# A change to a kernel

A Trainium2 kernel in raw Bass. Each change is traced through the code before it is run; then its result is given, and at the end why.

## The inputs

From the reference program:

~~~python
D_MODEL = 1024
BATCH = 1
SEQ = 1024
DEPTH = 1
DEC_BATCH = 8
DEC_SEQ = 1
PAST_LEN = 2048
PAGE_SIZE = 128
NSA_HEADS = 8
NSA_KV_HEADS = 2
NSA_GROUP = NSA_HEADS // NSA_KV_HEADS
HEAD_DIM = 64
ROPE_DIM = HEAD_DIM // 4
ROPE_THETA = 500000.0
CMP_BLOCK = 32
CMP_STRIDE = 16
SEL_BLOCK = 64
SEL_TOPN = 16
WINDOW = 512
Q_BLOCK = 128
FORCE_BONUS = 1000.0
N_NSA_ROWS = 4
DN_HEADS = 4
DN_HEAD_DIM = 128
DN_WIDTH = DN_HEADS * DN_HEAD_DIM
DN_CONV = 4
DN_CHUNK = 64
N_GROUPS = 4
EXPERTS_PER_GROUP = 8
N_EXPERTS = N_GROUPS * EXPERTS_PER_GROUP
TOP_K = 2
D_EXPERT = 512
MOE_BLOCK = 128
EPS = 1e-6
NSA_Q_COLS = NSA_HEADS * HEAD_DIM
NSA_KV_COLS = NSA_KV_HEADS * HEAD_DIM
SPLIT_SIZES = (NSA_Q_COLS,) + (NSA_KV_COLS,) * 6 + (NSA_HEADS * 3, 3 * DN_WIDTH, DN_HEADS, DN_HEADS, DN_WIDTH, D_MODEL, D_MODEL)
IN_COLS = sum(SPLIT_SIZES)
kernel_name = 'hybrid_nsa_gdn_hmoe_step'
~~~

The reference program's inputs, by name, type and shape:

~~~text
x_prompt: float32 [1, 1024, 1024]
x_sample: float32 [8, 1, 1024]
cache_nsa: float32 [1, 160, 128, 4, 2, 64]
page_table: int32 [8, 16]
state_win: float32 [1, 8, 512, 2, 2, 64]
state_dn_conv: float32 [1, 8, 3, 1536]
state_dn_S: float32 [1, 8, 4, 128, 128]
norm_mix: float32 [1, 1024]
w_in: float32 [1, 1024, 5408]
q_norm: float32 [1, 64]
k_norm: float32 [1, 3, 64]
cmp_pos: float32 [1, 2, 32, 64]
w_cmp: float32 [1, 2, 32, 64, 64]
dn_conv_w: float32 [1, 4, 1536]
dn_A_log: float32 [1, 4]
dn_dt_bias: float32 [1, 4]
dn_norm: float32 [1, 128]
w_proj_a: float32 [1, 512, 1024]
w_proj_b: float32 [1, 512, 1024]
w_out: float32 [1, 1024, 1024]
norm_ffn: float32 [1, 1024]
w_router_g: float32 [1, 1024, 4]
b_router_g: float32 [1, 4]
w_router_e: float32 [1, 1024, 32]
b_router_e: float32 [1, 32]
w_gate: float32 [1, 32, 1024, 512]
w_up: float32 [1, 32, 1024, 512]
w_down: float32 [1, 32, 512, 1024]
~~~

## The kernel

This version passes the check below. Parts that the changes do not touch are left out, as marked.

~~~python
from contextlib import ExitStack
import numpy as np
import concourse.bass as bass
from concourse import mybir
BF16 = mybir.dt.bfloat16
F32 = mybir.dt.float32
I32 = mybir.dt.int32
ALU = mybir.AluOpType
ACT = mybir.ActivationFunctionType
AX = mybir.AxisListType
P = 128
D = 1024
KD = D // P
TP = 1024
TS = 8
TT = TP + TS
NT = TP // P
# ... lines 18 to 21 left out
NH, NKV, HD = 8, 2, 64
ROT = 8
DH, DD = 4, 128
DW = DH * DD
NE, NG, EPG = 32, 4, 8
# ... lines 27 to 34 left out
MAXBLK = 53
# ... lines 36 to 39 left out
RAB, RZ, RW = 1304, 1312, 1824
def constants():
    cols, where, at = [], {}, 0
# ... lines 43 to 89 left out
CONST, WHERE = constants()
# ... lines 91 to 95 left out
    def at(self, name, offset, shape, dt=F32):
        self.n += 1
        return self.nc.alloc_sbuf_tensor_at(f"{name}_{self.n}", shape, dt, offset=offset)
# ... lines 99 to 110 left out
class Region:
    def __init__(self, L, start, end):
        self.L, self.start, self.end = L, start, end
    def __call__(self, name, shape, dt=F32):
        size = int(np.prod(shape[1:])) * (2 if dt == mybir.dt.bfloat16 else 4)
        r = self.L.at(name, self.start, shape, dt)
        self.start += (size + 31) // 32 * 32
        assert self.start <= self.end, (name, self.start, self.end)
        return r
BASE = 16512
A_HT = BASE
A_CONST = A_HT + KD * TT * 4
A_OB = A_CONST + ((CONST.shape[1] * 4 + 31) // 32) * 32
A_R = A_OB + DH * TT * 4
A_RS = A_R + NT * RW * 4
A_DN = A_RS + RW * 4
A_OA = A_DN + 12 * TT * 4
A_FREE = A_OA + DH * TT * 4
A_QT = A_DN
A_KT = A_QT + 4 * TT * 4
# ... lines 131 to 137 stand in the diff
class Steps:
    def __init__(self, engine, semaphore):
        self.engine, self.semaphore, self.n = engine, semaphore, 0
    def __call__(self, ins):
        self.n += 1
        ins.then_inc(self.semaphore, 1)
        self.engine.wait_ge(self.semaphore, self.n)
def block_project(nc, L, PS, C, constants_in, table, x_p, x_s, norm_gain, w_in, hT, R, Rs, dnT, state_conv, conv_w, A_log, dt_bias, q_norm, k_norm, state_win, ab_p, ab_s,
                  out_conv_p, out_conv_s, kv_p, kv_s, win_p, win_s):
    NC = 12
    NR = 4 + 3 * TS
    ctx = ExitStack()
    with ctx:
# ... lines 151 to 157 left out
        x_loaded = [sem(f"x_loaded{i}") for i in range(4)]
# ... lines 159 to 161 left out
        N = Region(L, A_DN, A_OA)
        x4, junk, xn, rms, rs, ng = (N(n, [P] + d) for n, d in (("x", [4, D]), ("junk", [D]), ("xn", [2, D]), ("rms", [16]), ("rs", [16]), ("norm_gain", [KD])))
        sizes = [P] * NT + [TS]
        HEAD = WHERE["ones"][0]
        w = [L.at("w0", A_OB, [P, KD, 512]), L.at("w1", A_OA, [P, KD, 512])]
        wv = w_in.rearrange("(k p) n -> p k n", p=P)
        F = Region(L, A_FREE, A_END - 512)
# ... lines 169 to 179 left out
        tail = L.at("conv_tail", A_RS, [P, NC * P])[32:43, :]
# ... lines 181 to 184 left out
        for c, (pieces, at) in enumerate(loads):
            width = sum(b - a for a, b in pieces)
            first.append(len(units))
            if at is not None:
                for t in (range(NT + 1) if c < 6 else (NT, *range(NT))):
                    n = P if t < NT else TS
                    dst = R[:, t, at:at + width] if t < NT else Rs[0:TS, at:at + width]
                    if at == 0:
                        dst = dst.rearrange("p (j g d) -> p g j d", g=NKV, d=HD)
                    units.append((c, n, width, None, t, dst))
# ... lines 195 to 205 left out
        Z = 6
# ... lines 207 to 212 left out
        norm_at = {first[Z] + 3 + k: range(4 * k, 4 * k + 4) for k in range(6)}
# ... lines 214 to 219 left out
        def _(sp):
# ... lines 221 to 227 left out
            def tile(t):
                if t >= 4:
                    sp.wait_ge(xn_ready, t - 3)
                src = x_p[0, t * P:(t + 1) * P, :] if t < NT else x_s[:, 0, :]
                sp.dma_start(x4[0:sizes[t], t % 4, :], src).then_inc(x_loaded[t % 4], 16)
# ... lines 233 to 261 left out
        def _(pe):
# ... lines 263 to 296 left out
            def turn(t):
# ... lines 298 to 301 left out
                for k in range(KD):
# ... lines 303 to 317 left out
            for i, (c, m_rows, n, m, t, _) in enumerate(units):
# ... lines 319 to 325 left out
                for k in range(KD):
# ... lines 327 to 334 left out
                    ins = nc.tensor.matmul(PS[i % 4][0:m_rows, 0:n], lhsT, rhs, start=(k == 0), stop=(k == KD - 1))
# ... lines 336 to 351 left out
        def _(act):
# ... lines 353 to 364 left out
            def square(t):
                n = sizes[t]
                act.wait_ge(x_loaded[t % 4], 16 * (t // 4 + 1))
# ... lines 368 to 372 left out
            for i, (c, m_rows, n, m, t, dst) in enumerate(units):
                act.wait_ge(mm_done, i + 1)
                s = PS[i % 4][0:m_rows, 0:n]
                if i in sample_units:
                    s, dst = PS[i % 4][:, 0:n], parts[:, 0:n]
# ... lines 378 to 381 left out
                nc.scalar.copy(dst, s).then_inc(act_copied, 1)
# ... lines 383 to 400 left out
        def _(pool):
            pool.wait_ge(head_loaded, 16)
            for t, n in enumerate(sizes):
                pool.wait_ge(squares_done, t + 1)
                pool.tensor_scalar(rms[0:n, t:t + 1], rms[0:n, t:t + 1], 1.0 / D, EPS, ALU.mult, ALU.add).then_inc(msq_done, 1)
# ... lines 406 to 551 left out
def block_delta(nc, L, PS, C, dnT, ab, S_out):
    ctx = ExitStack()
    with ctx:
# ... lines 555 to 564 left out
        t, u = Region(L, A_OA, A_END - 512), Region(L, A_OB, A_R)
# ... lines 566 to 568 left out
        Wb, Bf, X = (t(n, C4) for n in ("W", "B_first", "X"))
# ... lines 570 to 901 left out
def block_delta_sample(nc, L, PS, C, state_S, dnT, ab_s, Os, S_out):
    ctx = ExitStack()
    with ctx:
# ... lines 905 to 909 left out
        t = Region(L, A_OA, A_OS)
# ... lines 911 to 988 left out
def block_gate_compress(nc, L, PS, C, dnT, Os, R, Rs, dn_norm, obT, gates_p, gates_s, qT, kT, cmp_pos, w_cmp, cpos, kv_cmp):
    ctx = ExitStack()
    with ctx:
# ... lines 992 to 998 left out
        T = Region(L, A_FREE, A_OS)
# ... lines 1000 to 1131 left out
def load_pair_weights(nc, engine, w_cmp, W, loaded):
    for i in range(2):
        for t in range(2):
            for a in range(2):
                engine.dma_start(W[64 * t:64 * t + 64, i, :, a, :],
                                 w_cmp[i, 16 * a:16 * a + 16].rearrange("(q t) d e -> t d q e", t=2)[t]).then_inc(loaded, 16)
def block_cmp_norm(nc, L, PS, C, k_gain, n, B, kc, kcT, base, end, bank=0, values=None):
    ctx = ExitStack()
    with ctx:
        sem = L.signals.named(f"r{B}_")
        loaded, mean_done, r_done, k_ready, tp_done, copied, dve_step = map(sem, ("loaded", "mean", "r", "k_ready", "tp", "copied", "dve_step"))
        T = Region(L, base, end)
# ... lines 1144 to 1191 left out
def block_attend_prompt(nc, L, PS, C, qT, kT, kcT, kv_cmp, R, gates, oaT):
# ... lines 1193 to 1195 left out
    with ctx:
# ... lines 1197 to 1199 left out
        T = Region(L, A_MID - 2 * TT * 4, A_OA)
        T2 = Region(L, A_FREE, A_SMALL)
# ... lines 1202 to 1229 left out
        def at(i, branch, k):
            return (CMP, SEL + k * P, WINB + (k - window(i)) * P)[branch]
# ... lines 1232 to 1255 left out
        def _(pe):
            def score(u, k):
# ... lines 1258 to 1260 left out
                for piece in seg[k]:
# ... lines 1262 to 1264 left out
                    for part in piece:
# ... lines 1266 to 1347 left out
        def _(dve):
            step = Steps(dve, dve_step)
            def maxima(u, k):
# ... lines 1351 to 1354 left out
                for piece in seg[k]:
                    dve.wait_ge(s_done, n + 1)
                    for part in piece:
# ... lines 1358 to 1421 left out
        def _(act):
            def exps(u, k):
# ... lines 1424 to 1430 left out
                for piece in seg[k]:
                    job = 3 * u + max((3, 1, 2)[part[0]] for part in piece)
# ... lines 1433 to 1435 left out
                    for part in piece:
# ... lines 1437 to 1453 left out
def load_keys(queue, cache, pages, stage, key_loaded, s):
    for p in range(HP):
        n = HP * s + p
        page = queue.value_load(pages[0:1, n:n + 1], min_val=0, max_val=cache.shape[0] - 1)
        queue.dma_start(stage[s % 3][:, p], cache[bass.ds(page, 1), :, 0:3 * P].rearrange("a t (i c) -> (a t) i c", c=P)).then_inc(key_loaded[s % 3], 16)
class Values:
    def __init__(self, nc, L, cache, pages):
# ... lines 1461 to 1464 left out
        self.tail = L.at("v_tail", A_SMALL - 1024, [P, 2, P])
        self.stage = [L.at(f"v_stage{i}", A_DN + 12288 * i, [P, n, P]) for i, n in enumerate((14, 24, 24))]
        self.pairs = L.at("v_pairs", A_R + 8192, [P, 32, P])
        self.weights = L.at("v_weights", A_R, [P, 16, P])
        homes = ((self.early, 0), (self.pairs, 16), (self.weights, 48), (self.tail, 64), (self.stage[1], 66), (self.stage[2], 90), (self.stage[0], 114))
        self.home = {first + i: tile[:, i, :] for tile, first in homes for i in range(tile.shape[1])}
    def load(self, queue, loaded, first, end):
        for n in range(first, end):
            page = queue.value_load(self.pages[0:1, n:n + 1], min_val=0, max_val=self.cache.shape[0] - 1)
            queue.dma_start(self.home[n], self.cache[bass.ds(page, 1), :, 3 * P:4 * P].rearrange("a t c -> (a t) c")).then_inc(loaded[n // 64], 16)
def block_window_keys(nc, L, PS, C, state_win, page_table, qT, kT, gates_s, qbd, snew, g64, pages, sw, cache, stage, key_loaded):
    ctx = ExitStack()
    with ctx:
# ... lines 1478 to 1480 left out
        kw = L.at("w_k", A_R, [P, TS, WIN // P, P])
        kwT = L.at("w_kT", A_R + 16384, [P, TS, WIN])
# ... lines 1483 to 1534 left out
def block_cache_keys(nc, L, PS, C, cache, pages, w_cmp, cpos, qbd, kcs, vcs, stage, key_loaded, values):
    ctx = ExitStack()
    with ctx:
# ... lines 1538 to 1540 left out
        X_ = Region(L, A_R, A_RS)
        W = X_("k_w", [P, 2, 8, 2, 64])
        T2 = [X_(f"k_T2{i}", [P, 2, 2, 8, P]) for i in range(2)]
        T3 = [X_(f"k_T3{i}", [P, PAST]) for i in range(2)]
        Y = Region(L, A_DN + 36864, A_OA - 2080)
# ... lines 1546 to 1589 left out
        def _(act):
            load_pair_weights(nc, act, w_cmp, W, w_loaded)
# ... lines 1592 to 1611 left out
        def _(pe):
# ... lines 1613 to 1623 left out
            def compress(b, c):
# ... lines 1625 to 1633 left out
                for q in range(8):
                    ins = nc.tensor.matmul(PS[6][:, c * P:(c + 1) * P], W[:, i, q, :, :].rearrange("p a e -> p (a e)"), T2[b % 2][:, i, g, q, :],
# ... lines 1636 to 1667 left out
def load_gate_weights(queue, w_in, q, wg, g_loaded):
    wv = w_in.rearrange("(k p) n -> p k n", p=P)
    for i, at in enumerate((MA0, MB0)):
        queue.dma_start(wg[q % 3][:, :, i, :], wv[:, :, at + 256 * q:at + 256 * q + 256]).then_inc(g_loaded[q % 3], 16)
def block_attend_sample(nc, L, PS, C, values, state_win, kcsT, vcs, qbd, snew, g64, sw, Rs, oaT, w_in, wg, g_loaded, w_a, wa, wa_loaded):
    ctx = ExitStack()
    with ctx:
# ... lines 1675 to 1680 left out
        X = Region(L, A_R + 40960, A_R + 49152)
        ss = L.at("b_ss", A_R + 49152, [64, PAST + 1])
        PT = L.at("b_PT", A_DN + 7168, [P, NPAGE, 64])
        wT = L.at("b_wT", A_DN + 11264, [P, WIN // P, 64])
        vw = L.at("b_vw", A_R + 24576, [P, TS, WIN // P, P])
# ... lines 1686 to 1692 left out
        def _(sp):
# ... lines 1694 to 1698 left out
            load_gate_weights(sp, w_in, 0, wg, g_loaded)
# ... lines 1700 to 1812 left out
def block_merge(nc, L, PS, C, w_in, w_b, w_out, hT, oaT, obT, mixed, wg, g_loaded, wa, wa_loaded, wo, wo_loaded):
    ctx = ExitStack()
    with ctx:
        sem = L.signals.named("x_")
        wb_loaded, mm_done, sig_done, t_done, m_done = map(sem, ("wb_loaded", "mm", "sig", "t", "m"))
        wb = L.at("x_wb", A_DN, [P, 4, D])
        T = Region(L, A_R + 32768, A_R + 41856)
        sg = [T(f"x_sig{i}", [P, 2, 512]) for i in range(2)]
        units = [(m, t0, n) for m in range(KD) for t0, n in THIRDS]
        block = ctx.enter_context(nc.Block())
        @block.sync
        def _(sp):
            sp.dma_start(wb[:, :, :], w_b.rearrange("(j p) n -> p j n", p=P)).then_inc(wb_loaded, 16)
            for q in range(1, 4):
                if q >= 3:
                    sp.wait_ge(mm_done, 6 * (q - 2))
                load_gate_weights(sp, w_in, q, wg, g_loaded)
            for i in range(2):
                sp.wait_ge(mm_done, 6 * (i + 2))
                sp.dma_start(wo[i][:, :, :], w_out[512 * i:512 * i + 512].rearrange("(k p) n -> p k n", p=P)).then_inc(wo_loaded, 16)
        @block.tensor
        def _(pe):
            for u, (m, t0, n) in enumerate(units):
# ... lines 1836 to 1841 left out
                for i in range(2):
                    for k in range(KD):
                        ins = nc.tensor.matmul(PS[b + i][:, 0:n], wg[q % 3][:, k, i, c:c + P], hT[:, k, t0:t0 + n], start=(k == 0), stop=(k == KD - 1))
# ... lines 1845 to 1853 left out
                act.wait_ge(mm_done, u + 1)
                if u >= 2:
                    act.wait_ge(m_done, u - 1)
                for i in range(2):
                    nc.scalar.activation(sg[u % 2][:, i, 0:n], PS[4 * (u % 2) + i][:, 0:n], ACT.Sigmoid).then_inc(sig_done, 1)
        @block.vector
        def _(dve):
            for u, (m, t0, n) in enumerate(units):
                for i in range(2):
                    dve.wait_ge(sig_done, 2 * u + i + 1)
                    nc.vector.tensor_tensor(sg[u % 2][:, i, 0:n], sg[u % 2][:, i, 0:n], PS[4 * (u % 2) + 2 + i][:, 0:n], ALU.mult).then_inc(t_done, 1)
        @block.gpsimd
        def _(pool):
# ... lines 1867 to 1873 stand in the diff
        small_loaded, scaled, zeroed, zero_stored, mm_done, x1_done, sq_done, mean_done, r_done, xn_done, h2_done, tp_done, x1T_done, lg_done, lg_copied, summed = map(
            sem, ("small", "scaled", "zeroed", "zero_stored", "mm", "x1", "sq", "mean", "r", "xn", "h2", "tp", "x1T", "lg", "lg_copied", "summed"))
        x_loaded = [sem("x_loaded0"), sem("x_loaded1")]
        h2_stored = [sem("h2_stored0"), sem("h2_stored1")]
        x1_stored = [sem(f"x1_stored{i}") for i in range(3)]
        Y = Region(L, A_HT, A_CONST)
        x = Y("o_x", [P, 2, D])
        junk = Y("o_junk", [P, D])
# ... lines 1882 to 1895 stand in the diff
        def store(sp, t):
            n = tiles[t][1]
            sp.wait_ge(h2_done, t + 1)
            sp.dma_start(h2_rows[t * P:t * P + n, :], h2p[0:n, t % 2, :]).then_inc(h2_stored[t % 2], 16)
        @block.sync
        def _(sp):
            for t, n in tiles:
                if t >= 2:
                    sp.wait_ge(x1_done, t - 1)
                src = x_p[0, t * P:(t + 1) * P, :] if t < NT else x_s[:, 0, :]
                sp.dma_start(x[0:n, t % 2, :], src).then_inc(x_loaded[t % 2], 16)
                if t == 0:
                    sp.dma_start(gain[:, :], norm_ffn.unsqueeze(0).to_broadcast([P, D])).then_inc(small_loaded, 16)
                    sp.dma_start(gk[:, :], norm_ffn.rearrange("(k p) -> p k", p=P), allow_slow_non_contiguous=True).then_inc(small_loaded, 16)
                    sp.dma_start(wr[:, :, 0:NG], w_rg.rearrange("(k p) n -> p k n", p=P)).then_inc(small_loaded, 16)
                    sp.dma_start(wr[:, :, NG:NG + NE], w_re.rearrange("(k p) n -> p k n", p=P)).then_inc(small_loaded, 16)
                    sp.dma_start(bias[:, 0:NG], b_rg.unsqueeze(0).to_broadcast([P, NG])).then_inc(small_loaded, 16)
# ... lines 1913 to 1918 stand in the diff
            sp.wait_ge(zeroed, 1)
            sp.dma_start(h2_rows[TT:TT + 1, :], zrow[:, :]).then_inc(zero_stored, 16)
            sp.wait_ge(zero_stored, 16)
        @block.tensor
        def _(pe):
            def project(t, n):
                if t >= 2:
                    pe.wait_ge(x1_done, t - 1)
                for half in range(2):
                    for k in range(KD):
                        ins = nc.tensor.matmul(PS[2 * (t % 2) + half][0:n, :], mixed[k][:, t * P:t * P + n], wo[k // 4][:, k % 4, 512 * half:512 * half + 512], start=(k == 0), stop=(k == KD - 1))
                ins.then_inc(mm_done, 1)
            pe.wait_ge(wo_loaded, 32)
            project(0, P)
            for t, n in tiles:
# ... lines 1934 to 1938 left out
                for k in range(KD):
                    ins = nc.tensor.transpose(PS[4 + k // 4][:, (k % 4) * P:(k % 4) * P + n], x1[0:n, t % 3, k * P:(k + 1) * P], C["ident"][0:n, 0:n])
# ... lines 1941 to 1946 left out
                for k in range(KD):
                    ins = nc.tensor.matmul(PS[6 + t % 2][0:n, 0:NG + NE], x1T[:, t % 2, k, 0:n], wr[:, k, :], start=(k == 0), stop=(k == KD - 1))
                ins.then_inc(lg_done, 1)
        @block.vector
        def _(dve):
            nc.vector.memset(zrow[:, :], 0.0).then_inc(zeroed, 1)
            nc.vector.memset(logits[:, NT, :], 0.0).then_inc(zeroed, 1)
            dve.wait_ge(zeroed, 2)
            def copy_logits(t, n):
                dve.wait_ge(lg_done, t + 1)
                nc.vector.scalar_tensor_tensor(logits[0:n, t, :], PS[6 + t % 2][0:n, 0:NG + NE], r[0:n, t:t + 1], bias[0:n, :], ALU.mult, ALU.add).then_inc(lg_copied, 1)
            dve.wait_ge(small_loaded, 96)
            nc.vector.tensor_tensor(wr[:, :, :], wr[:, :, :], gk[:, :].unsqueeze(2).to_broadcast([P, KD, NG + NE]), ALU.mult).then_inc(scaled, 1)
            for t, n in tiles:
                dve.wait_ge(mm_done, t + 1)
                dve.wait_ge(x_loaded[t % 2], 16 * (t // 2 + 1))
# ... lines 1963 to 1966 left out
                for half in range(2):
                    s = slice(512 * half, 512 * half + 512)
                    ins = nc.vector.tensor_tensor(x1[0:n, t % 3, s], PS[2 * (t % 2) + half][0:n, :], x[0:n, t % 2, s], ALU.add)
# ... lines 1970 to 1973 left out
                nc.vector.tensor_scalar(h2[0:n, t % 2, :], x1[0:n, t % 3, :], r[0:n, t:t + 1], None, ALU.mult).then_inc(xn_done, 1)
# ... lines 1975 to 1978 left out
        def _(act):
            for t, n in tiles:
# ... lines 1981 to 1983 left out
                nc.scalar.activation(junk[0:n, :], x1[0:n, t % 3, :], ACT.Square, accum_out=ss[0:n, t:t + 1]).then_inc(sq_done, 1)
                act.dma_start(y_p[t * P:(t + 1) * P, :] if t < NT else y_s, x1[0:n, t % 3, :]).then_inc(x1_stored[t % 3], 16)
# ... lines 1986 to 1993 left out
        @block.gpsimd
        def _(pool):
            pool.wait_ge(small_loaded, 96)
            for t, n in tiles:
                pool.wait_ge(sq_done, t + 1)
                nc.gpsimd.tensor_scalar(mean[0:n, t:t + 1], ss[0:n, t:t + 1], 1.0 / D, EPS, ALU.mult, ALU.add).then_inc(mean_done, 1)
                pool.wait_ge(mean_done, t + 1)
                nc.gpsimd.tensor_tensor(r[0:n, t:t + 1], mean[0:n, t:t + 1], C["mhalf"][0:n, 0:1], ALU.pow).then_inc(r_done, 1)
                pool.wait_ge(xn_done, t + 1)
                if t >= 2:
                    pool.wait_ge(h2_stored[t % 2], 16 * (t // 2))
                nc.gpsimd.tensor_tensor(h2p[0:n, t % 2, :].rearrange("p (k r j) -> p k r j", k=KD // 2, r=2), by_row(h2[0:n, t % 2, :]), by_row(gain[0:n, :]),
                                        ALU.mult).then_inc(h2_done, 1)
# ... lines 2007 to 2022 stand in the diff
    ctx = ExitStack()
    with ctx:
# ... lines 2025 to 2031 stand in the diff
        mx, gi, den = N("mx", 1), N("gi", 1), N("den", 1)
        ga, gb = N("ga", NG), N("gb", NG)
        le, tmp, tmp2 = N("le", NE), N("tmp", NE), N("tmp2", NE)
        oh = [N("oh1", NE), N("oh2", NE)]
        m1, m2, ei = N("m1", 1), N("m2", 1), N("ei", 1)
        A = N("A", NE)
        before = Y("t_before", [P, NT1 + 1, NE])
        ex, w1 = N("ex", 1), N("w1", 1)
        count, over, end, end2, shift, eid128 = (Y("t_" + s, [P, NE]) for s in ("count", "over", "end", "end2", "shift", "eid128"))
        cmpb = Y("t_cmp", [P, NE, NTHR])
        eb = Y("t_eb", [P, MAXOVER, NE])
        ebs = Y("t_ebs", [P, MAXOVER])
        slotf, pos, base = N("slotf", 2), N("pos", 2), N("base", 2)
        iota, blk128 = Y("t_iota", [P, SLOTS]), Y("t_blk128", [P, MAXBLK])
        Z = Region(L, A_OB + 4096, A_R)
        hot, eq, val = Z("t_hot", [P, 2 * NT1, SLOTS]), Z("t_eq", [P, 2 * NT1, MAXBLK]), Y("t_val", [P, 2 * NT1, 2, MAXBLK])
# ... lines 2048 to 2051 left out
        def _(dve):
# ... lines 2053 to 2122 left out
                step(V.tensor_tensor(eq[:, r, :], blk128[:, :].unsqueeze(1).to_broadcast([P, m, MAXBLK]), basec[:, r].to_broadcast([P, m, MAXBLK]), ALU.is_equal))
                for c, x in enumerate((C["tok"], weight[:, :, :].rearrange("p t k -> p (t k)"))):
                    ins = V.tensor_tensor(val[:, r, c, :], eq[:, r, :], x[:, r].unsqueeze(2).to_broadcast([P, m, MAXBLK]), ALU.mult)
                ins.then_inc(hot_ready, 1)
            step(V.tensor_tensor(eb[:, :, :], cur[:, :].unsqueeze(1).to_broadcast([P, MAXOVER, NE]), C["blkid"][:, 0:MAXOVER].unsqueeze(2).to_broadcast([P, MAXOVER, NE]), ALU.is_le))
            step(V.tensor_reduce(ebs[:, :], eb[:, :, :], AX.X, ALU.add))
            V.tensor_scalar(blocks[0:1, NE:NE + MAXOVER], ebs[0:1, :], float(NE - 1), None, ALU.min)
            V.tensor_scalar(blocks[0:1, MAXBLK:MAXBLK + 1], cur[0:1, NE - 1:NE], float(NE), None, ALU.add)
            dve.wait_ge(table_done, 1)
            slot = slice(0, SLOTS)
            V.tensor_scalar(tokens[slot, 0:MAXBLK, 0], PS[3][slot, 0:MAXBLK], float(TT), None, ALU.add)
            step(V.tensor_scalar(far[slot, :], PS[3][slot, 0:MAXBLK], float(-TS), 4096.0, ALU.is_lt, ALU.mult))
            V.scalar_tensor_tensor(tokens[slot, 0:MAXBLK, 1], PS[3][slot, 0:MAXBLK], float(TS), far[slot, :], ALU.add, ALU.add)
# ... lines 2136 to 2144 stand in the diff
            nc.scalar.copy(iota[:, :], PS[2][:, 0:SLOTS]).then_inc(iota_ready, 1)
            act.wait_ge(exp_in, 1)
            nc.scalar.activation(ga[:, :, :], ga[:, :, :], ACT.Exp).then_inc(exp_done, 1)
            act.wait_ge(exp_in, 2)
            nc.scalar.activation(ex[:, :, :], ex[:, :, :], ACT.Exp).then_inc(exp_done, 1)
            act.wait_ge(weights_copied, 1)
            for j in range(3):
                nc.scalar.copy(slot_weight[SLOTS:P, :, j], slot_weight[32 * j:32 * j + 32, :, j])
        @block.tensor
        def _(pe):
            nc.tensor.matmul(PS[2][:, 0:P], C["ones"], C["strictT"], start=True, stop=True).then_inc(iota_done, 1)
            pe.wait_ge(a_ready, 1)
            cols = lambda x: x.rearrange("p t e -> p (t e)")
            nc.tensor.matmul(PS[0][:, 0:NE * NT1], C["strictT"], cols(A[:, :, :]), start=True, stop=False)
            nc.tensor.matmul(PS[0][:, 0:NE * NT1], C["ones"], cols(before[:, 0:NT1, :]), start=False, stop=True)
            nc.tensor.matmul(PS[1][:, 0:NE], C["ones"], before[:, NT1, :], start=True, stop=True).then_inc(rank_done, 1)
            for i in range(2 * NT1):
                n = P if i < 2 * NT else TS
                if i % (2 * NT1 // PARTS) == 0:
                    pe.wait_ge(hot_ready, i // (2 * NT1 // PARTS) + 1)
                ins = nc.tensor.matmul(PS[3][0:SLOTS, 0:2 * MAXBLK], hot[0:n, i, :], val[0:n, i, :, :].rearrange("p c b -> p (c b)"), start=(i == 0), stop=(i == 2 * NT1 - 1))
            ins.then_inc(table_done, 1)
def block_experts(nc, L, PS, C, weights, h2_rows, tokens, slot_weight, blocks, y_p, y_s):
# ... lines 2168 to 2174 stand in the diff
        T = Region(L, A_HT, A_CONST)
        x = [T(f"f_x{i}", [P, D]) for i in range(2)]
        xT = [T(f"f_xT{i}", [P, KD, SLOTS]) for i in range(2)]
        sg, a = T("f_sg", [P, 3, P]), T("f_a", [P, 3, P])
        aT = T("f_aT", [P, 3, P])
        out = [T(f"f_out{i}", [P, D]) for i in range(2)]
        gidx, sidx = (T(f"f_idx{i}", [P, 2, 2], I32) for i in range(2))
        NQ = 3 * P
        row = [slice(32 * t, 32 * t + 32) for t in range(4)]
        slot = slice(0, SLOTS)
        block = ctx.enter_context(nc.Block())
        def further(engine, each):
            n = engine.value_load(blocks[0:1, MAXBLK:MAXBLK + 1], min_val=NE, max_val=MAXBLK)
            with ExitStack() as open_tests:
                for b in range(NE, MAXBLK):
                    open_tests.enter_context(engine.If(n > b))
                    each(b)
        @block.sync
# ... lines 2193 to 2199 stand in the diff
                load(b, b % 3, b)
            def each(b):
                load(b, b % 3, sp.value_load(blocks[0:1, b:b + 1], min_val=0, max_val=NE - 1))
            further(sp, each)
        @block.gpsimd
        def _(pool):
            def gather(b):
                pool.indirect_dma_start(out=x[b % 2][slot, :], out_offset=None, in_=h2_rows,
                                        in_offset=bass.IndirectOffsetOnAxis(ap=tokens[slot, b, 0:1], axis=0),
                                        bounds_check=TT if b < 2 else TT - 1, oob_is_err=False).then_inc(x_loaded[b % 2], 16)
            def scatter(b):
                pool.wait_ge(out_act, b + 1)
                pool.wait_ge(out_dve, b + 1)
                if b >= 1:
                    pool.wait_ge(stored[1 - b % 2], 32 * ((b - 1) // 2 + 1))
                for c, y in enumerate((y_p, y_s)):
                    pool.indirect_dma_start(out=y, out_offset=bass.IndirectOffsetOnAxis(ap=tokens[slot, b, c:c + 1], axis=0), in_=out[b % 2][slot, :], in_offset=None,
                                            bounds_check=y.shape[0] - 1, oob_is_err=False, compute_op=ALU.add).then_inc(stored[b % 2], 16)
            gather(0)
            gather(1)
# ... lines 2220 to 2227 stand in the diff
            pool.wait_ge(x_loaded[1], 16 * (NE // 2 + 1))
            def each(b):
# ... lines 2230 to 2237 stand in the diff
            def transpose_rows(b, par, count):
                pe.wait_ge(x_loaded[par], 16 * count)
                if b >= 1:
                    pe.wait_ge(xT_act, b)
                    pe.wait_ge(xT_dve, b)
                for k in range(KD):
                    ins = nc.tensor.transpose(PS[k // 4][:, (k % 4) * SLOTS:(k % 4 + 1) * SLOTS], x[par][slot, k * P:(k + 1) * P], C["ident"][slot, slot])
                ins.then_inc(xt_done, 1)
            def gate_and_up(b, w, par, w_count):
                pe.wait_ge(xT_act, b + 1)
                pe.wait_ge(xT_dve, b + 1)
                pe.wait_ge(gu_loaded[w], 32 * w_count)
                for m, bank in ((wg[w], 2), (wu[w], 3)):
                    for k in range(KD):
                        for t in range(3):
                            nc.tensor.matmul(PS[bank][row[t], 0:NQ], xT[par][:, k, row[t]], m[:, k, 0:NQ], start=(k == 0), stop=(k == KD - 1))
                        for t in range(3):
                            ins = nc.tensor.matmul(PS[bank][row[3], P * t:P * t + P], xT[par][:, k, row[t]], m[:, k, NQ:FE], start=(k == 0 and t == 0), stop=(k == KD - 1 and t == 2))
# ... lines 2256 to 2261 left out
            def down(b, w, w_count):
                pe.wait_ge(aT_done, b + 1)
                pe.wait_ge(d_loaded[w], 16 * w_count)
                if b >= 1:
                    pe.wait_ge(out_act, b)
                    pe.wait_ge(out_dve, b)
                part = lambda t, k: aT[:, k, row[t]] if k < 3 else aT[:, t, row[3]]
                for k in range(4):
                    for t in range(3):
                        nc.tensor.matmul(PS[5][row[t], :], part(t, k), wd[w][:, k, 0:512], start=(k == 0), stop=(k == 3))
                    for t in range(2):
                        nc.tensor.matmul(PS[5][row[3], 256 * t:256 * t + 256], part(t, k), wd[w][:, k, 768:D], start=(k == 0 and t == 0), stop=(k == 3 and t == 1))
                for k in range(4):
                    for t in range(3):
                        nc.tensor.matmul(PS[6][row[t], 0:256], part(t, k), wd[w][:, k, 512:768], start=(k == 0), stop=(k == 3))
                    ins = nc.tensor.matmul(PS[6][row[3], 0:256], part(2, k), wd[w][:, k, 768:D], start=(k == 0), stop=(k == 3))
                ins.then_inc(down_done, 1)
            for b in range(2):
                transpose_rows(b, b, 1)
            for b in range(NE):
                gate_and_up(b, b % 3, b % 2, b // 3 + 1)
                if b >= 1:
                    down(b - 1, (b - 1) % 3, (b - 1) // 3 + 1)
                transposes(b)
                transpose_rows(b + 2, b % 2, b // 2 + 2)
            down(NE - 1, (NE - 1) % 3, (NE - 1) // 3 + 1)
# ... lines 2288 to 2295 stand in the diff
            def copy_rows(b, par):
                act.wait_ge(xt_done, b + 1)
                nc.scalar.copy(xT[par][:, 0:4, :], PS[0][:, 0:4 * SLOTS].rearrange("p (k n) -> p k n", k=4)).then_inc(xT_act, 1)
            def silu(b):
                act.wait_ge(gu_done, b + 1)
                nc.scalar.activation(sg[:, :, :], PS[2][:, 0:NQ].rearrange("p (j n) -> p j n", j=3), ACT.Silu).then_inc(silu_done, 1)
            def copy_out(b, par, count):
                act.wait_ge(down_done, b + 1)
                if b >= 2:
                    act.wait_ge(stored[par], 32 * count - 32)
                nc.scalar.copy(out[par][slot, 0:512], PS[5][slot, :])
                nc.scalar.copy(out[par][row[0], 768:D], PS[5][row[3], 0:256])
                nc.scalar.copy(out[par][row[1], 768:D], PS[5][row[3], 256:512]).then_inc(out_act, 1)
            for b in range(2):
                copy_rows(b, b)
            for b in range(NE):
                silu(b)
                if b >= 1:
                    copy_out(b - 1, (b - 1) % 2, (b - 1) // 2 + 1)
                copy_rows(b + 2, b % 2)
# ... lines 2316 to 2323 stand in the diff
            def copy_rows(b, par):
                dve.wait_ge(xt_done, b + 1)
                nc.vector.tensor_copy(xT[par][:, 4:8, :], PS[1][:, 0:4 * SLOTS].rearrange("p (k n) -> p k n", k=4)).then_inc(xT_dve, 1)
            def weighted(b, weight):
                dve.wait_ge(silu_done, b + 1)
                nc.vector.tensor_tensor(a[:, :, :], sg[:, :, :], PS[3][:, 0:NQ].rearrange("p (j n) -> p j n", j=3), ALU.mult).then_inc(prod_done, 1)
                dve.wait_ge(prod_done, b + 1)
                nc.vector.tensor_tensor(a[:, :, :], a[:, :, :], weight.to_broadcast([P, 3, P]), ALU.mult).then_inc(a_done, 1)
            def copy_out(b, par, count):
                dve.wait_ge(down_done, b + 1)
                if b >= 2:
                    dve.wait_ge(stored[par], 32 * count - 32)
                nc.vector.tensor_copy(out[par][slot, 512:768], PS[6][slot, 0:256])
                nc.vector.tensor_copy(out[par][row[2], 768:D], PS[6][row[3], 0:256]).then_inc(out_dve, 1)
            def copies(b):
                dve.wait_ge(at_done, b + 1)
                nc.vector.tensor_copy(aT[:, :, :], PS[4][:, 0:NQ].rearrange("p (j n) -> p j n", j=3)).then_inc(aT_done, 1)
            for b in range(2):
                copy_rows(b, b)
            for b in range(NE):
                weighted(b, slot_weight[:, b, :].unsqueeze(2))
                if b >= 1:
                    copy_out(b - 1, (b - 1) % 2, (b - 1) // 2 + 1)
                copies(b)
                copy_rows(b + 2, b % 2)
            copy_out(NE - 1, 1, NE // 2)
# ... lines 2350 to 2357 stand in the diff
    whole = nc.alloc_psum_tensor("psum", [P, 4096], F32)
    PS = [whole[:, 512 * i:512 * i + 512] for i in range(8)] + [whole[:, :]]
    table = L.at("constants", A_CONST, [P, CONST.shape[1]])
    C = {name: table[:, a:a + n] for name, (a, n) in WHERE.items()}
    hT = L.at("hT", A_HT, [P, KD, TT])
    R = L.at("R", A_R, [P, NT, RW])
    Rs = L.at("Rs", A_RS, [TS, RW])
    dnT = L.at("dnT", A_DN, [P, 12, TT])
    ab_p = L.at("ab_p", A_END - 512, [P, NT, 8])
    ab_s = L.at("ab_s", A_END - 256, [TS, 1, 8])
    rows = lambda ap: ap.rearrange("b t i g d -> b t (i g d)")
    block_project(nc, L, PS, C, I["shape_constants"], table, I["x_prompt"], I["x_sample"], I["norm_mix"][0], I["w_in"][0], hT, R, Rs, dnT, I["state_dn_conv"][0], I["dn_conv_w"][0], I["dn_A_log"][0], I["dn_dt_bias"][0],
                  I["q_norm"][0], I["k_norm"][0], rows(I["state_win"][0]), ab_p, ab_s, O["conv_prompt"][0, 0], O["conv_sample"][0],
                  rows(O["kv_prompt"][0])[0], rows(O["kv_sample"][0])[:, 0], rows(O["win_prompt"][0])[0], rows(O["win_sample"][0]))
    obT = L.at("obT", A_OB, [P, DH, TT])
    Os = L.at("Os", A_OS, [TS, DW])
    block_delta(nc, L, PS, C, dnT, ab_p, O["S_prompt"][0, 0])
    block_delta_sample(nc, L, PS, C, I["state_dn_S"][0], dnT, ab_s, Os, O["S_sample"][0])
    L.signals.renew()
    S = Region(L, A_SMALL, A_END)
# ... lines 2378 to 2381 left out
    block_gate_compress(nc, L, PS, C, dnT, Os, R, Rs, I["dn_norm"][0], obT, gates_p, gates_s, qT, kT, I["cmp_pos"][0], I["w_cmp"][0], cpos, kv_cmp)
    block_cmp_norm(nc, L, PS, C, I["k_norm"][0, 2], NCP, 1, kv_cmp[0:NCP, 0:1, :], kcT, A_FREE, A_SMALL)
    block_attend_prompt(nc, L, PS, C, qT, kT, kcT, kv_cmp, R, gates_p, oaT)
    L.signals.renew()
    Z = Region(L, A_FREE, A_SMALL)
    kcs, vcs, kcsT, qbd = Z("kcs", [P, TS, P]), Z("vcs", [P, TS, P]), Z("kcsT", [P, TS, P]), Z("qbd", [P, TS, 64])
    snew, g64 = Z("snew", [64, 2]), Z("g64", [64, 3])
    pages = Z("pages", [1, TS * NPAGE], I32)
    sw = L.at("sw", A_OA - 2080, [64, WIN + 1])
    wg = [L.at(f"x_wg{i}", at, [P, KD, 2, 256]) for i, at in enumerate((A_R, A_DN + 16384, A_DN + 32768))]
    wa = L.at("x_wa", A_R + 16384, [P, 4, D])
    wo = [L.at(f"o_w{i}", at, [P, 4, D]) for i, at in enumerate((A_DN + 16384, A_DN + 32768))]
    g_loaded = [nc.alloc_semaphore(f"g_loaded{i}") for i in range(3)]
    wa_loaded, wo_loaded = nc.alloc_semaphore("wa_loaded"), nc.alloc_semaphore("wo_loaded")
    cache = I["cache_nsa"][0].rearrange("n t i g d -> n t (i g d)")
    stage = [L.at(f"k_stage{i}", A_DN + 12288 * i, [P, HP, 3, P]) for i in range(3)]
    key_loaded = [nc.alloc_semaphore(f"key_loaded{i}") for i in range(3)]
    values = Values(nc, L, cache, pages)
    block_window_keys(nc, L, PS, C, rows(I["state_win"][0]), I["page_table"], qT, kT, gates_s, qbd, snew, g64, pages, sw, cache, stage, key_loaded)
    block_cache_keys(nc, L, PS, C, cache, pages, I["w_cmp"][0], cpos, qbd, kcs, vcs, stage, key_loaded, values)
    block_cmp_norm(nc, L, PS, C, I["k_norm"][0, 2], NCS, TS, kcs[0:NCS, :, :], kcsT, A_R + 24576, A_R + 40960, 4, values)
    block_attend_sample(nc, L, PS, C, values, rows(I["state_win"][0]), kcsT, vcs, qbd, snew, g64, sw, Rs, oaT, I["w_in"][0], wg, g_loaded, I["w_proj_a"][0], wa, wa_loaded)
    L.signals.renew()
    lo, hi = L.at("mixed_lo", A_R + 41856, [P, 4, TT]), L.at("mixed_hi", A_FREE, [P, 4, TT])
    mixed = [(lo, hi)[m // 4][:, m % 4, :] for m in range(KD)]
    block_merge(nc, L, PS, C, I["w_in"][0], I["w_proj_b"][0], I["w_out"][0], hT, oaT, obT, mixed, wg, g_loaded, wa, wa_loaded, wo, wo_loaded)
    K = Region(L, A_OB, A_R)
    logits, tokens, weight, blocks = K("logits", [P, NT + 1, NG + NE]), K("tokens", [P, MAXBLK + 2, 2], I32), K("weight", [P, NT + 1, 2]), K("blocks", [1, 64], I32)
# ... lines 2410 to 2418 stand in the diff
        "norm_mix", "w_in", "q_norm", "k_norm", "cmp_pos", "w_cmp", "dn_conv_w", "dn_A_log", "dn_dt_bias", "dn_norm",
        "w_proj_a", "w_proj_b", "w_out", "norm_ffn", "w_router_g", "b_router_g", "w_router_e", "b_router_e",
        "w_gate", "w_up", "w_down"]
_OUTS = [("y_prompt", (1, TP, D)), ("y_sample", (TS, 1, D)), ("kv_prompt", (1, 1, TP, 4, NKV, HD)), ("kv_sample", (1, TS, 1, 4, NKV, HD)),
         ("win_prompt", (1, 1, WIN, 2, NKV, HD)), ("win_sample", (1, TS, WIN, 2, NKV, HD)),
         ("conv_prompt", (1, 1, 3, 3 * DW)), ("conv_sample", (1, TS, 3, 3 * DW)),
         ("S_prompt", (1, 1, DH, DD, DD)), ("S_sample", (1, TS, DH, DD, DD))]
def kernel(**inputs):
    import concourse.bacc as bacc
    from concourse.bass_utils import run_bass_kernel_spmd
    nc = bacc.Bacc("TRN2", target_bir_lowering=False, num_devices=1)
    arrays = {name: np.ascontiguousarray(inputs[name]) for name in _INS}
    arrays["shape_constants"] = CONST
# ... lines 2432 to 2436 left out
~~~

## The check

Each version is built for the chip and then run in the instruction-level simulator with its race detector on. The run must end, and the outputs must be finite and agree with the reference within bounds. A version can fail by a data race, a semaphore race, a deadlock, NaN or inf, wrong values, a read of memory that it has not written, or a refusal by the build. The simulator fills memory that was never written with NaN and refuses most reads of bytes that still belong to an earlier tile.

## Change 1, to the kernel above

~~~diff
--- before.py
+++ after.py
@@ -131,7 +131,7 @@
 A_MID = A_KT + 4 * TT * 4
 A_END = 229344
 THIRDS = [(TT // 3 * i, TT // 3) for i in range(3)]
-A_W = A_R + (NT + 1) * D * 4
+A_PIECE = A_R + 128
 A_SMALL = A_END - 4096
 A_OS = A_SMALL - 2048
 GROUPS = ((Q0, 8, 0), (KS0, 2, 8), (KW0, 2, 10))
@@ -1867,7 +1867,7 @@
             for u, (m, t0, n) in enumerate(units):
                 pool.wait_ge(t_done, 2 * u + 2)
                 nc.gpsimd.tensor_tensor(mixed[m][:, t0:t0 + n], sg[u % 2][:, 0, 0:n], sg[u % 2][:, 1, 0:n], ALU.add).then_inc(m_done, 1)
-def block_out(nc, L, PS, C, x_p, x_s, norm_ffn, w_rg, w_re, b_rg, b_re, mixed, wo, wo_loaded, h2_rows, logits, y_p, y_s):
+def block_out(nc, L, PS, C, weights, x_p, x_s, norm_ffn, w_rg, w_re, b_rg, b_re, mixed, wo, wo_loaded, h2_rows, logits, y_p, y_s):
     ctx = ExitStack()
     with ctx:
         sem = L.signals.named("o_")
@@ -1882,14 +1882,15 @@
         h2 = Y("o_h2", [P, 2, D])
         x1T = Y("o_x1T", [P, 2, KD, P])
         gain = Y("o_gain", [P, D])
-        Z = Region(L, A_R, A_R + 32768)
-        x1 = Z("o_x1", [P, 3, D])
+        load_gate, load_up, load_down = weights[5:]
+        x1 = L.at("o_x1", A_OB + 4096, [P, 3, D])
+        h2p = L.at("o_h2p", A_PIECE + 32768, [P, 2, D])
+        zrow = L.at("o_zero", A_RS, [1, D])
+        Z = Region(L, A_PIECE + 147456, A_SMALL)
         wr = Z("o_wr", [P, KD, NG + NE])
         gk = Z("o_gk", [P, KD])
         bias = Z("o_bias", [P, NG + NE])
-        h2p = Z("o_h2p", [P, 2, D])
         by_row = lambda x: x.rearrange("p (k j r) -> p k r j", k=KD // 2, r=2)
-        zrow = Z("o_zero", [1, D])
         ss, mean, r = Z("o_ss", [P, 16]), Z("o_mean", [P, 16]), Z("o_r", [P, 16])
         tiles = [(t, P) for t in range(NT)] + [(NT, TS)]
         block = ctx.enter_context(nc.Block())
@@ -1913,6 +1914,8 @@
                     sp.dma_start(bias[:, NG:NG + NE], b_re.unsqueeze(0).to_broadcast([P, NE])).then_inc(small_loaded, 16)
                 if t >= 1:
                     store(sp, t - 1)
+                if t in (2, 3, 4, 5):
+                    (load_gate, load_up, load_down, load_gate)[t - 2](sp, t // 5, t // 5)
             store(sp, NT)
             sp.wait_ge(h2_stored[0], 16 * 5)
             sp.wait_ge(h2_stored[1], 16 * 4)
@@ -2007,16 +2010,19 @@
 def expert_weights(L, w_gate, w_up, w_down):
     sem = L.signals.named("f_")
     gu_loaded, d_loaded = ([sem(n + str(i)) for i in range(3)] for n in ("gu_loaded", "d_loaded"))
-    W = [L.at(f"f_W{i}", A_R + 49152 * i, [P, 3 * 4096]) for i in range(3)]
-    wg, wu = ([w[:, o:o + 4096].rearrange("p (k n) -> p k n", k=KD) for w in W] for o in (0, 4096))
-    wd = [w[:, 8192:12288].rearrange("p (k n) -> p k n", k=4) for w in W]
+    piece = lambda name, i, k: L.at(f"f_{name}", A_PIECE + 16384 * i, [P, k, 4096 // k])
+    wg, wu = ([piece(name, i, KD) for i in at] for name, at in (("wg", (0, 7, 5)), ("wu", (1, 2, 6))))
+    wd = [piece("wd", i, 4) for i in (4, 3, 8)]
     of = lambda w, e: w[bass.ds(e, 1)]
-    def load_gate_and_up(queue, i, e):
-        for dst, w in ((wg[i], w_gate), (wu[i], w_up)):
-            queue.dma_start(dst.rearrange("p (k r) n -> p k (r n)", r=2), of(w.rearrange("e (k p r) n -> e p k (r n)", p=P, r=2), e).rearrange("a p k n -> (a p) k n")).then_inc(gu_loaded[i], 16)
+    def load_rows(queue, dst, w, i, e):
+        queue.dma_start(dst[i][:, :, :].rearrange("p (k r) n -> p k (r n)", r=2), of(w.rearrange("e (k p r) n -> e p k (r n)", p=P, r=2), e).rearrange("a p k n -> (a p) k n")).then_inc(gu_loaded[i], 16)
+    def load_gate(queue, i, e):
+        load_rows(queue, wg, w_gate, i, e)
+    def load_up(queue, i, e):
+        load_rows(queue, wu, w_up, i, e)
     def load_down(queue, i, e):
-        queue.dma_start(wd[i], of(w_down.rearrange("e (k p) n -> e p k n", p=P), e).rearrange("a p k n -> (a p) k n")).then_inc(d_loaded[i], 16)
-    return wg, wu, wd, gu_loaded, d_loaded, load_gate_and_up, load_down
+        queue.dma_start(wd[i][:, :, :], of(w_down.rearrange("e (k p) n -> e p k n", p=P), e).rearrange("a p k n -> (a p) k n")).then_inc(d_loaded[i], 16)
+    return wg, wu, wd, gu_loaded, d_loaded, load_gate, load_up, load_down
 def block_route(nc, L, PS, C, logits, weight, tokens, slot_weight, blocks, weights):
     NT1 = NT + 1
     PARTS = 3
@@ -2025,7 +2031,7 @@
         sem = L.signals.named("t_")
         step_sem, exp_in, exp_done, a_ready, rank_done, iota_done, iota_ready, hot_ready, table_done, weights_copied = map(
             sem, ("step", "exp_in", "exp", "a_ready", "rank", "iota", "iota_ready", "hot_ready", "table", "weights_copied"))
-        load_gate_and_up, load_down = weights[5:]
+        load_gate, load_up, load_down = weights[5:]
         Y = Region(L, A_HT, A_CONST)
         g, e = logits[:, :, 0:NG], logits[:, :, NG:NG + NE]
         N = lambda name, n: Y("t_" + name, [P, NT1, n])
@@ -2136,9 +2142,11 @@
             V.tensor_copy(slot_weight[slot, :, :], PS[3][slot, MAXBLK:2 * MAXBLK].unsqueeze(2).to_broadcast([SLOTS, MAXBLK, 3])).then_inc(weights_copied, 1)
         @block.sync
         def _(sp):
-            for e in range(3):
-                load_gate_and_up(sp, e, e)
-                load_down(sp, e, e)
+            load_up(sp, 1, 1)
+            load_down(sp, 1, 1)
+            load_gate(sp, 2, 2)
+            load_up(sp, 2, 2)
+            load_down(sp, 2, 2)
         @block.scalar
         def _(act):
             act.wait_ge(iota_done, 1)
@@ -2168,7 +2176,7 @@
     ctx = ExitStack()
     with ctx:
         sem = L.signals.named("f_")
-        wg, wu, wd, gu_loaded, d_loaded, load_gate_and_up, load_down = weights
+        wg, wu, wd, gu_loaded, d_loaded, load_gate, load_up, load_down = weights
         xt_done, xT_act, xT_dve, gu_done, silu_done, prod_done, a_done, at_done, aT_done, down_done, out_act, out_dve, gidx_ready, sidx_ready, scattered = map(
             sem, ("xt", "xT_act", "xT_dve", "gu", "silu", "prod", "a", "at", "aT", "down", "out_act", "out_dve", "gidx", "sidx", "scattered"))
         x_loaded, stored = ([sem(n + str(i)) for i in range(2)] for n in ("x_loaded", "stored"))
@@ -2193,7 +2201,8 @@
         def _(sp):
             def load(b, w, e):
                 sp.wait_ge(gu_done, b - 2)
-                load_gate_and_up(sp, w, e)
+                load_gate(sp, w, e)
+                load_up(sp, w, e)
                 sp.wait_ge(down_done, b - 2)
                 load_down(sp, w, e)
             for b in range(3, NE):
@@ -2220,8 +2229,9 @@
             for b in range(NE):
                 pool.wait_ge(xt_done, b + 1)
                 gather(b + 2)
-                if b >= 1:
-                    scatter(b - 1)
+                if b >= 2:
+                    scatter(b - 2)
+            scatter(NE - 2)
             scatter(NE - 1)
             pool.wait_ge(stored[1], 32 * (NE // 2))
             pool.wait_ge(x_loaded[0], 16 * (NE // 2 + 1))
@@ -2230,8 +2240,8 @@
                 pool.wait_ge(xt_done, b + 1)
                 gather(b + 2)
                 scatter(b)
+                pool.wait_ge(x_loaded[b % 2], 16 * (b // 2 + 2))
                 pool.wait_ge(stored[b % 2], 32 * (b // 2 + 1))
-                pool.wait_ge(x_loaded[b % 2], 16 * (b // 2 + 2))
             further(pool, each)
         @block.tensor
         def _(pe):
@@ -2288,8 +2298,8 @@
             def each(b):
                 gate_and_up(b, b % 3, b % 2, b // 3 + 1)
                 transposes(b)
+                down(b, b % 3, b // 3 + 1)
                 transpose_rows(b + 2, b % 2, b // 2 + 2)
-                down(b, b % 3, b // 3 + 1)
             further(pe, each)
         @block.scalar
         def _(act):
@@ -2316,8 +2326,8 @@
             copy_out(NE - 1, 1, NE // 2)
             def each(b):
                 silu(b)
+                copy_out(b, b % 2, b // 2 + 1)
                 copy_rows(b + 2, b % 2)
-                copy_out(b, b % 2, b // 2 + 1)
             further(act, each)
         @block.vector
         def _(dve):
@@ -2350,8 +2360,8 @@
             def each(b):
                 weighted(b, slot_weight[:, b, :].unsqueeze(2))
                 copies(b)
+                copy_out(b, b % 2, b // 2 + 1)
                 copy_rows(b + 2, b % 2)
-                copy_out(b, b % 2, b // 2 + 1)
             further(dve, each)
 def build(nc, I, O):
     L = Layout(nc)
@@ -2410,9 +2420,9 @@
     slot_weight = K("slot_weight", [P, MAXBLK, 3])
     assert K.start <= A_OB + 4096
     h2_rows = nc.dram_tensor("h2_rows", [TT + 1, D], F32, kind="Internal").ap()
-    block_out(nc, L, PS, C, I["x_prompt"], I["x_sample"], I["norm_ffn"][0], I["w_router_g"][0], I["w_router_e"][0],
+    weights = expert_weights(L, I["w_gate"][0], I["w_up"][0], I["w_down"][0])
+    block_out(nc, L, PS, C, weights, I["x_prompt"], I["x_sample"], I["norm_ffn"][0], I["w_router_g"][0], I["w_router_e"][0],
               I["b_router_g"][0], I["b_router_e"][0], mixed, wo, wo_loaded, h2_rows, logits, O["y_prompt"][0], O["y_sample"][:, 0])
-    weights = expert_weights(L, I["w_gate"][0], I["w_up"][0], I["w_down"][0])
     block_route(nc, L, PS, C, logits, weight, tokens, slot_weight, blocks, weights)
     block_experts(nc, L, PS, C, weights, h2_rows, tokens, slot_weight, blocks, O["y_prompt"][0], O["y_sample"][:, 0])
 _INS = ["x_prompt", "x_sample", "cache_nsa", "page_table", "state_win", "state_dn_conv", "state_dn_S",
~~~

### Trace

1. Hunks in order.
 - `A_PIECE = A_R + 128` replaces `A_W`.
 - `block_out` takes `weights`. `o_x1` moves to `A_OB + 4096`, `o_h2p` to `A_PIECE + 32768`, `o_zero` to `A_RS`. Region `Z` now starts at `A_PIECE + 147456` and holds `o_wr`, `o_gk`, `o_bias`, `o_ss`, `o_mean`, `o_r`.
 - `sp` of `block_out` starts four weight loads at t = 2..5.
 - `expert_weights` uses nine 16384-byte pieces, and the gate and up loads are split.
 - `block_route` `sp` loads the other five pieces.
 - `block_experts`: `load` calls the split loaders, `scatter` lags by two, and the tail waits are swapped.
 - The `each` bodies of PE, ACT and DVE put the output ahead of the next transposes or copies.
 - `build` calls `expert_weights` before `block_out`.

2. Addresses relative to A_R, with TT = 1032.
 - A_RS = 8·1824·4 = 58368.
 - A_DN = 58368 + 7296 = 65664.
 - A_OA = 65664 + 12·1032·4 = 115200.
 - A_FREE = 115200 + 4·1032·4 = 131712.
 - Piece i covers 128 + 16384·i: p0 128..16512, p1 16512..32896, p2 32896..49280, p3 49280..65664, p4 65664..82048, p5 82048..98432, p6 98432..114816, p7 114816..131200, p8 131200..147584.

3. What is live during `block_out`?
 - `wo` at A_DN+16384 and A_DN+32768 is 82048..98432 and 98432..114816, exactly p5 and p6.
 - `mixed_lo` at 41856, size 4·1032·4 = 16512, ends at 58368.
 - `mixed_hi` at A_FREE covers 131712..148224.

4. Do the early loads hit live bytes?
 - t=2 is `load_gate(sp, 0, 0)` into wg[0] = p0, formerly `x_wg0`.
 - t=3 is up 0 into p1, formerly `wa` and 128 bytes of `x_sig`.
 - t=4 is down 0 into p4, formerly `x_wb`.
 - t=5 is `load_gate(sp, 1, 1)` (5//5 = 1) into wg[1] = p7, formerly `oaT`.
 - All of these belong to the merge block, which has ended. None meets 41856..58368, 82048..114816 or 131712..148224. This closes.

5. The moved buffers.
 - `o_h2p` is 32896..41088, below `mixed_lo` at 41856.
 - `o_zero` is at 58368, exactly where `mixed_lo` ends, and its 4096 bytes stay inside p3.
 - `o_x1` takes 12288 bytes from A_OB+4096 to A_OB+16384, below A_R at A_OB+16512. `assert K.start <= A_OB + 4096` keeps `logits` off it.
 - p2 and p3 are loaded only in `block_route`, after `sp.wait_ge(h2_stored[...])` and `sp.wait_ge(zero_stored, 16)`.
 - The closing waits on `x1_stored`, needed before route writes `t_hot` there, are in left-out lines, so no finding rests on them.

6. Region `Z` starts at 128 + 147456 = 147584. Is that past everything live? `mixed_hi` ends at 148224, so it is not: 640 bytes overlap. The first tensor in Z is `wr = Z("o_wr", [P, KD, NG + NE])`, 8·36·4 = 1152 bytes, covering 147584..148736. `o_gk` starts at 148736 and is clear. p8 ends at 147584, so Z was placed against the weight pieces and not against `mixed_hi`.

7. Which elements of `mixed` are hit? `mixed[7]` is `hi[:, 3, :]`, starting at 131712 + 3·4128 = 144096. The overlap begins at column (147584 − 144096)/4 = 872 and runs to column 1031, on all 128 partitions. `block_merge` writes them under `mixed[m][:, t0:t0 + n]`, last third 688..1031.

8. When are they read and overwritten?
 - `sp` issues the two `wr` DMAs at t == 0, each incrementing `small_loaded`.
 - PE reads `mixed[k][:, t * P:t * P + n]`. Projects 0 to 5 read columns up to 767 and are clean.
 - Project 6 reads 768..895, including 872..895. Project 7 reads 896..1023 and project 8 reads 1024..1031, both wholly overwritten at k = 7.

9. Is this an unordered access, hence a race?
 - DVE has `dve.wait_ge(small_loaded, 96)`, then scales `wr`, then enters the tile loop.
 - Six DMAs of 16 give 96, so both `wr` DMAs have landed. The Trainium skill says the full count means that all data landed.
 - project(6) begins with `pe.wait_ge(x1_done, t - 1)`, that is 5, which only the DVE loop can supply after that wait. The scale also precedes those x1 operations on the FIFO DVE queue.
 - So the DMA writes and the scaling precede PE's reads on every schedule, and the merge writes belong to an earlier Block. The reads are ordered and see router weights, with no race on these bytes.

10. Consequence. PE sums k = 7 with scaled `wr` values in place of `mixed[7]` for tokens 872..1031. Those values are initialised and finite. They go into x1, which is stored to `y_p` and `y_s`, and also drive the router logits, expert choice and `h2_rows`. So 160 tokens, the eight sample tokens included, lose 128 of 1024 contraction terms and gain unrelated ones. `wr` itself stays intact, since nothing writes `mixed` in this block.

11. Remaining hunks: weight pieces.
 - wg is (0,7,5), wu (1,2,6), wd (4,3,8). All nine numbers differ.
 - Route loads up 1 (p2), down 1 (p3), gate 2 (p5, old `wo[0]`), up 2 (p6, old `wo[1]`) and down 2 (p8, old `mixed_hi`), after `block_out` ended.
 - `gu_loaded[w]` still gets 32 per expert and `d_loaded[w]` 16, matching `32 * w_count` and `16 * w_count`.

12. Lagged scatter: a cycle? At pool b, `scatter(b - 2)` needs `out_act` and `out_dve` ≥ b−1, from copy_out(b−2) in ACT and DVE trip b−1. That copy needs the stored count of scatter(b−4), issued at pool trip b−2. PE trip b−1 needs gather(b+1), issued at pool trip b−1. Every dependency points back. At the end scatters 30 and 31 follow. copy_out(31) needs scatter(29), issued at trip 31. No cycle.

13. Tail `each`: PE does down(b) before transpose_rows(b+2), and ACT and DVE do copy_out(b) before copy_rows(b+2). The engines agree and pool's scatter(b) waits only for the outputs. The swapped pool waits require the same two counts. This closes.

14. Weighing. The certain fault is the 640-byte overlap of `o_wr` with `mixed_hi`, met at project(6). It is ordered by `small_loaded` and `x1_done`, so it should show as finite wrong outputs; a race report or a stale-tile refusal is the lesser alternative. Forecast: the values disagree with the reference in late prompt tokens and in the sample tokens.

Verdict before the run: it gives wrong values (chance of passing: 4 in 100).

### Result

The version read memory that it had not written, or went out of bounds.

~~~text
RuntimeError: Attempt to read data for sbuf tensor mixed_hi_172_16028 (id: 177) accessed memory that's potentially conflicting with
  - o_wr_198_16935 (line 98, 
~~~

## Trying a fix

Step 6 found it: `mixed_hi`, the tensor read, extends to A_R + 148224, while `o_wr`, the tensor in conflict, starts at A_R + 147584. The message is cut after line 98. The scratch needs 1536 bytes clear of `mixed_hi`; `o_zero` leaves 3200 before A_DN.

~~~diff
--- before.py
+++ after.py
@@ -1887,5 +1887,5 @@
         h2p = L.at("o_h2p", A_PIECE + 32768, [P, 2, D])
         zrow = L.at("o_zero", A_RS, [1, D])
-        Z = Region(L, A_PIECE + 147456, A_SMALL)
+        Z = Region(L, A_RS + 4096, A_DN)
         wr = Z("o_wr", [P, KD, NG + NE])
         gk = Z("o_gk", [P, KD])
~~~

Relative to A_R the scratch now covers 62464 to 64000, after `o_zero` and below piece 4 at 65664. It lies in piece 3, which is loaded only by the next block, so neither the four early loads nor `mixed` meets it. The region's 3200 bytes hold its 1536. A fault hidden behind the first, in the early loads, the left-out closing waits or the lagged scatter, is the main remaining risk. Chance of passing: 86 in 100.

The patched version passed the check.

The run confirms that the scratch no longer meets `mixed_hi` and that the nine-piece layout passes with it; the patched version was not run on a chip. The patch cures the fault, adds no wait and gives up no early load. No single hunk is proven alone. The forecast's "loaded only by the next block" is false: `load` in `block_experts` refills piece 3 too, later and without harm. No second printed place needs mending.

## Why change 1 failed

The rule is the checker's, suggested by the wording under "The check" and borne out by the refusal: most reads are refused when another tensor has claimed their bytes. Before the change, `Z = Region(L, A_R, A_R + 32768)` kept all this scratch below `mixed_lo` at A_R + 41856, so its place alone protected the operands.

A chip would be harmed (not run): by the code, the ordered DMAs and scaling replace those operands, giving wrong rows.

The trace in hindsight. Steps 6 to 8 reached the real cause with the right numbers. The miss is in step 14, which ranked "a race report or a stale-tile refusal" as "the lesser alternative" to wrong values. It assumed, after step 10's "initialised and finite", that the read would proceed. The check's own wording made a refusal the likelier result beforehand: the simulator "refuses most reads of bytes that still belong to an earlier tile", and tensors here are separate `L.at` allocations over fixed addresses, so a `mixed_hi` read of bytes last written as `o_wr` is refused before any output is compared. Step 10's values describe a chip, not this check. Step 9's ordering through `small_loaded` and `x1_done` stands: it rules out a race on these bytes and makes the bad read certain.

No second fault was named, and none showed. The deadlock argument in step 12 and the tail order in step 13 agree with the patched version, which keeps those lines. Two side claims were too strong, without effect on the result: step 5's "loaded only in `block_route`" holds for the first loads alone, since `load` in `block_experts` refills those pieces, and step 13's `scatter(b)` waits also for `stored[1 - b % 2]`, a count that the pool has already waited for by then.

To carry over. When scratch is re-placed by fixed offsets, compare each new byte range, start and end, with that of every tensor still to be read, in that block or later, here `mixed_hi` as well as the weight pieces; for most reads a certain ordered overlap meets the checker's ownership refusal before any value comparison.
